# A change to a kernel

A Trainium2 kernel in Tile. Each change is traced through the code before it is run; then its result is given, and at the end why.

## The inputs

From the reference program:

~~~python
D_MODEL = 1024
BATCH = 1
SEQ = 512
DEPTH = 1
FOX_HEADS = 8
FOX_HEAD_DIM = 64
FOX_WIDTH = FOX_HEADS * FOX_HEAD_DIM
Q_BLOCK = 128
SSD_HEADS = 8
SSD_HEAD_DIM = 64
SSD_WIDTH = SSD_HEADS * SSD_HEAD_DIM
SSD_GROUPS = 2
SSD_STATE = 64
SSD_CONV = 4
SSD_CHUNK = 128
SSD_CONV_DIM = SSD_WIDTH + 2 * SSD_GROUPS * SSD_STATE
S5_GROUP = 16
S5_WIDTH = 512
S5_GROUPS = S5_WIDTH // S5_GROUP
S5_STATE = 64
D_FF = 2816
FFN_CONV = 3
N_BRANCH = 3
BRANCH_WIDTH = 512
ALPHA = (2 * DEPTH) ** 0.25
BETA = (8 * DEPTH) ** -0.25
LN_EPS = 1e-5
RMS_EPS = 1e-5
D_IN_PROJ = 3 * FOX_WIDTH + FOX_HEADS + SSD_WIDTH + SSD_CONV_DIM + SSD_HEADS + S5_WIDTH + N_BRANCH * D_MODEL
kernel_name = "fox_ssd_s5_gated_hybrid_deepnorm"
_first_inputs = setup_inputs
_narrow_inputs = setup_inputs
~~~

The reference program's inputs, by name, type and shape:

~~~text
x: float32 [1, 512, 1024]
w_in: float32 [1, 1024, 6416]
fox_f_bias: float32 [1, 8]
ssd_conv_w: float32 [1, 4, 768]
ssd_conv_b: float32 [1, 768]
ssd_dt_bias: float32 [1, 8]
ssd_a_log: float32 [1, 8]
ssd_d: float32 [1, 8]
ssd_norm_w: float32 [1, 512]
s5_a_re: float32 [1, 32, 64]
s5_a_im: float32 [1, 32, 64]
s5_b_re: float32 [1, 32, 64, 16]
s5_b_im: float32 [1, 32, 64, 16]
s5_c_re: float32 [1, 32, 16, 64]
s5_c_im: float32 [1, 32, 16, 64]
s5_log_step: float32 [1, 32]
s5_d: float32 [1, 512]
s5_w_glu: float32 [1, 512, 512]
s5_b_glu: float32 [1, 512]
w_branch: float32 [1, 3, 512, 1024]
b_gate: float32 [1, 3, 1024]
w_out: float32 [1, 1024, 1024]
ln1_g: float32 [1, 1024]
ln1_b: float32 [1, 1024]
ffn_w_up: float32 [1, 1024, 5632]
ffn_conv_w: float32 [1, 3, 5632]
ffn_conv_b: float32 [1, 5632]
ffn_w_down: float32 [1, 2816, 1024]
ln2_g: float32 [1, 1024]
ln2_b: float32 [1, 1024]
~~~

## The kernel

This version passes the check below. Parts that the changes do not touch are left out, as marked.

~~~python
from contextlib import ExitStack
import numpy as np
import concourse.bass as bass
import concourse.tile as tile
from concourse import mybir
from concourse._compat import with_exitstack
F32 = mybir.dt.float32
F32R = mybir.dt.float32r
I32 = mybir.dt.int32
AF = mybir.ActivationFunctionType
ALU = mybir.AluOpType
AX = mybir.AxisListType
P = 128
L = 512
D = 1024
KT = D // P
NB = L // P
H = 8
DFF = 2816
NF = DFF // P
ALPHA = 2.0 ** 0.25
EPS = 1e-5
BIG = 1e30
GELU_C = 0.7978845608028654
LOG1P = [2.0 / 1, 2.0 / 3, 2.0 / 5, 2.0 / 7, 2.0 / 9, 2.0 / 11, 2.0 / 13, 2.0 / 15]
TWO_PI_HI = 6.28125
TWO_PI_MID = 0.0019340515136718750
TWO_PI_LO = 1.2556659146e-06
INV_TWO_PI = 0.15915494309189535
MAGIC = 12582912.0
PI_SAFE = 3.1415925
EXP_LO, EXP_HI = -87.0, 88.0
LOG2E = 1.4426950408889634
LN2_HI, LN2_LO = 0.693359375, -2.12194440e-4
EXP_C = [1.0, 1.0, 1 / 2, 1 / 6, 1 / 24, 1 / 120, 1 / 720, 1 / 5040]
COLS = {}
_c = 0
for _n, _w in [("b_gate", 24), ("ssd_w", 24), ("ssd_b", 6), ("norm_w", 4), ("b_glu", 4),
               ("ln1_g", 8), ("ln1_b", 8), ("ffn_w", 132), ("ffn_b", 44),
               ("a_re", 32), ("a_im", 32), ("log_step", 32), ("sgn", 2), ("a_log", 8), ("ssd_d", 8)]:
    COLS[_n] = (_c, _c + _w)
    _c += _w
NCOLS = _c
NSLOT = 62
AHEAD = 3
ORDER = ("xbc0 xbc1 xbc2 xbc3 xbc4 z xbc5".split() + ["g"] * 8 + "v qk0 g g g qk1 g g g qk2 g g g qk3".split()
         + ["g"] * 7 + ["glu0", "glu1"])
DNLAG = 2
class Stream:
    def __init__(self, tc, raw, ring, ahead, plan, slots, keep):
        self.tc, self.nc, self.raw, self.ring, self.ahead = tc, tc.nc, raw, ring, ahead
        self.slots, self.keep = slots, keep
        self.plan, self.out, self.made, self.used = plan, [], 0, 0
    def prefetch(self, n):
        nc = self.nc
        while self.made < min(n, len(self.plan)):
            key, src = self.plan[self.made]
            w = self.raw.tile([P, 1024], F32, name="wraw", tag="wraw")
            if self.made:
                nc.sync.dma_start(out=w, in_=src)
            else:
                hi = self.ring.tile([P, 1024], F32R, name="whi", tag="whi")
                lo = self.ring.tile([P, 1024], F32R, name="wlo", tag="wlo")
                for hf in range(2):
                    h_ = slice(hf * 512, (hf + 1) * 512)
                    nc.sync.dma_start(out=w[:, h_], in_=src[:, h_])
                    nc.scalar.activation(hi[:, h_], w[:, h_], AF.Copy)
                    nc.vector.tensor_tensor(out=lo[:, h_], in0=w[:, h_], in1=hi[:, h_].bitcast(F32), op=ALU.subtract)
                    if not hf:
                        self.between()
                r = (hi, lo)
            if key in self.keep:
                r = []
                for hf in range(2):
                    hi, lo = (self.slots.tile([P, 512], F32R, name="wk" + c_, tag="s2") for c_ in "hl")
                    ws = w[:, hf * 512:(hf + 1) * 512]
                    nc.scalar.activation(hi, ws, AF.Copy)
                    nc.vector.tensor_tensor(out=lo, in0=ws, in1=hi.bitcast(F32), op=ALU.subtract)
                    r.append((hi, lo))
            elif self.made:
                hi = self.ring.tile([P, 1024], F32R, name="whi", tag="whi")
                lo = self.ring.tile([P, 1024], F32R, name="wlo", tag="wlo")
                nc.scalar.activation(hi, w, AF.Copy)
                nc.vector.tensor_tensor(out=lo, in0=w, in1=hi.bitcast(F32), op=ALU.subtract)
                r = (hi, lo)
            self.out.append(r)
            self.made += 1
    def get(self, *key):
        assert self.plan[self.used][0] == key, (self.plan[self.used][0], key)
        self.prefetch(self.used + 1 + self.ahead)
        self.used += 1
        return self.out[self.used - 1]
@with_exitstack
def hybrid_trunk_kernel(ctx: ExitStack, tc: tile.TileContext, a, out):
    nc = tc.nc
    pe, dve, act, pool, sp = nc.tensor, nc.vector, nc.scalar, nc.gpsimd, nc.sync
    const = ctx.enter_context(tc.tile_pool(name="const", bufs=1))
    rawp = ctx.enter_context(tc.tile_pool(name="rawp", bufs=2))
    ringp = ctx.enter_context(tc.tile_pool(name="ringp", bufs=4))
    accp = ctx.enter_context(tc.tile_pool(name="accp", bufs=4, space=bass.MemoryType.PSUM))
    psp = ctx.enter_context(tc.tile_pool(name="psp", bufs=4, space=bass.MemoryType.PSUM))
    tiny = ctx.enter_context(tc.tile_pool(name="tiny", bufs=1))
    xpool = ctx.enter_context(tc.tile_pool(name="xpool", bufs=4))
    half = ctx.enter_context(tc.tile_pool(name="half", bufs=NSLOT))
    def acc(shape=(P, 512)):
        return accp.tile(list(shape), F32, name="acc", tag="acc")
    def ps(shape=(P, 512)):
        return psp.tile(list(shape), F32, name="ps", tag="ps")
    def s2(shape, dt=F32, name="s2"):
        return half.tile(list(shape), dt, name=name, tag="s2")
    def pair(name):
        return s2([P, L], F32R, name=name + "h"), s2([P, L], F32R, name=name + "l")
    def x_tiles(name):
        t = [tuple(xpool.tile([P, 4, L], F32R, name=name + c_, tag="x8") for c_ in "hl") for _ in range(2)]
        return t, [(t[k // 4][0][:, k % 4, :], t[k // 4][1][:, k % 4, :]) for k in range(KT)]
    def small(shape, name, dt=F32):
        return const.tile(list(shape), dt, name=name, tag=name)
    def tmp(shape, name, bufs=2):
        return tiny.tile(list(shape), F32, name=name, tag=name, bufs=bufs)
    def tt(o, x, y, op, eng=None):
        (eng or dve).tensor_tensor(out=o, in0=x, in1=y, op=op)
    def ts(o, x, s1, op0, s2_=None, op1=None, eng=None):
        if op1 is None:
            (eng or dve).tensor_scalar(out=o, in0=x, scalar1=s1, scalar2=None, op0=op0)
        else:
            (eng or dve).tensor_scalar(out=o, in0=x, scalar1=s1, scalar2=s2_, op0=op0, op1=op1)
    def stt(o, x, s, y, op0, op1):
        dve.scalar_tensor_tensor(out=o, in0=x, scalar=s, in1=y, op0=op0, op1=op1)
    def split(hi, lo, x, scale=None):
        if scale is None:
            act.activation(hi, x, AF.Copy)
            tt(lo, x, hi.bitcast(F32), ALU.subtract)
        else:
            act.activation(hi, x, AF.Copy, scale=scale)
            stt(lo, x, scale, hi.bitcast(F32), ALU.mult, ALU.subtract)
    def mm3(o, w, x, first, last):
        pe.matmul(o, w[0], x[0], start=first, stop=False)
        pe.matmul(o, w[0], x[1], start=False, stop=False)
        pe.matmul(o, w[1], x[0], start=False, stop=last)
    def col(n, i, j=None):
        c0 = COLS[n][0]
        return cols[:, c0 + i:c0 + (i + 1 if j is None else j)]
    def last1(x):
        return x.rearrange("p (a o) -> p a o", o=1)
    plan = [(("u", j), a["w_u"][j]) for j in range(4)]
    gates = [(r, j) for j in reversed(range(KT)) for r in range(3)]
    def tiles_of(tok, gi):
        n_, j = tok.rstrip("0123456789"), int(tok.lstrip("abcdefghijklmnopqrstuvwxyz") or 0)
        if n_ in ("z", "v"):
            return [((n_, i), a["w_" + n_][i]) for i in range(4)]
        if n_ == "g":
            r, j = gates[gi]
            return [(("gate", r, j), a["w_gate"][8 * r + j])]
        return [((c_, j), a["w_" + c_][j]) for c_ in (n_ if n_ == "qk" else [n_])]
# ... lines 155 to 166 left out
    NR = 4
    keep = {("out", k) for k in range(KT)}
    plan += [(("dn", 1, i), a["w_dn"][1, i]) for i in range(NF // 2 - NR)]
    W = Stream(tc, rawp, ringp, AHEAD, plan, half, keep)
    _, xp = x_tiles("xt")
# ... lines 172 to 174 left out
    def load_x(k):
        xraw[k] = s2([P, L], name="xraw")
        sp.dma_start(out=xraw[k], in_=a["xT"][k])
# ... lines 178 to 184 left out
        sp.dma_start(out=fdw, in_=a["w_fd"])
        split(xp[0][0], xp[0][1], xraw[0])
        split(fd[:, :, 0:16], fd[:, :, 16:32], fdw)
    def second_x():
        load_x(1)
        split(xp[1][0], xp[1][1], xraw[1])
    W.between = second_x
# ... lines 192 to 198 left out
    ident = small([P, P], "ident")
    tri = small([P, P], "tri")
    def gemm_T(wid, consume):
        wh, wl = W.get(*wid)
        o = acc()
        for k in range(KT):
            s = slice(k * P, (k + 1) * P)
            mm3(o, (wh[:, s], wl[:, s]), xp[k], k == 0, k == KT - 1)
            if k == 3:
                yield
        with tc.high_priority():
            consume(o)
        yield
# ... lines 212 to 229 left out
    def fill_first():
# ... lines 231 to 255 left out
        sp.dma_start(out=tri, in_=a["tri"])
# ... lines 257 to 259 left out
        for j in range(4):
            u_consume(j, o[j])
        ts(hw, col("ssd_w", 0, 30), 0.5, ALU.mult)
        yield
    V = {}
    Wt = {}
    mhalf = small([P, 4], "mhalf")
    spl, cumt = small([P, 4, 16], "spl"), small([P, 4, 16], "cumt")
    ncumt = small([P, 4, 8], "ncumt")
    drc = tc.dram_tile([16, L], F32, name="drc")
    hw = small([P, 30], "hw")
    hbg, hb_gate = small([P, 4], "hbg"), small([P, 24], "hb_gate")
    def fd_task():
        fd_y = V.pop("fd_y")
        y_ps = ps([P, 4, 16])
        for b in range(NB):
            pe.matmul(y_ps[:, b, :], fd_y[:, b * P:(b + 1) * P], fdc[:, 3:19], start=True, stop=True)
        S64 = [P, 64]
        yk = tmp(S64, "fdyk", 1)
        dve.tensor_copy(yk, y_ps.rearrange("p a b -> p (a b)"))
        e_, s_, s2_, p_ = (tmp(S64, "fd" + c_, 1) for c_ in "espq")
        stt(e_, yk, -1.0, yk, ALU.mult, ALU.max)
        act.activation(e_, e_, AF.Exp, scale=-1.0)
        wd = small([P, 16], "wd")
        dve.memset(wd[:, 0:8], -1.0)
        act.activation(wd[:, 8:16], col("a_log", 0, 8), AF.Exp)
        ts(wd[:, 8:16], wd[:, 8:16], -1.0, ALU.mult)
        yield 1
        ts(s_, e_, 2.0, ALU.add)
        dve.reciprocal(s_, s_)
        tt(s_, s_, e_, ALU.mult)
        tt(s2_, s_, s_, ALU.mult)
        ts(p_, s2_, LOG1P[7], ALU.mult)
        for c_ in (6, 5, 4, 3, 2, 1):
            stt(p_, p_, LOG1P[c_], s2_, ALU.add, ALU.mult)
        stt(p_, p_, LOG1P[0], s_, ALU.add, ALU.mult)
        stt(spl.rearrange("p a b -> p (a b)"), yk, 0.0, p_, ALU.max, ALU.add)
        ld = small([P, 4, 16], "ld")
        tt(ld, spl, wd.rearrange("p (o a) -> p o a", o=1).to_broadcast([P, 4, 16]), ALU.mult)
        yield 2
        ld_ps = ps([16, L])
        for b in range(NB):
            pe.transpose(ld_ps[:, b * P:(b + 1) * P], ld[:, b, :], ident)
        ones = small([16, P], "ones")
        dve.memset(ones, 1.0)
        cum = s2([16, L], name="cum")
        init = None
        for b in range(NB):
            s = slice(b * P, (b + 1) * P)
            if b:
                init = tmp([16, 1], "cini", 4)
                tt(init, cum[:, b * P - 1:b * P], fdc[0:16, 2:3], ALU.mult)
            dve.tensor_tensor_scan(out=cum[:, s], data0=ones, data1=ld_ps[:, s],
                                   initial=init if b else 0.0, op0=ALU.mult, op1=ALU.add)
        yield 2
        sp.dma_start(out=drc, in_=cum)
        ct_ps = ps([P, 4, 16])
        for b in range(NB):
            pe.transpose(ct_ps[:, b, :], cum[:, b * P:(b + 1) * P], ident[0:16, 0:16])
        dve.tensor_copy(cumt, ct_ps)
        ts(ncumt, ct_ps[:, :, 0:8], -1.0, ALU.mult)
        ts(hbg, col("b_glu", 0, 4), 0.5, ALU.mult)
        ts(hb_gate, col("b_gate", 0, 24), 0.5, ALU.mult)
        V["cum"] = True
        yield 1
    G32 = [P, 32]
    SC = {}
    drg = tc.dram_tile([240, 4 * P], F32, name="drg")
    sg_neg, sg_pos = col("sgn", 0), col("sgn", 1)
    def exp_acc(o, x):
        k, r, p, keep = (tmp(G32, "ex" + c_, 1) for c_ in "krpm")
        ki = tiny.tile(G32, I32, name="exi", tag="exi", bufs=1)
        ts(keep, x, EXP_LO, ALU.is_ge)
        ts(r, x, EXP_LO, ALU.max, EXP_HI, ALU.min)
        ts(k, r, LOG2E, ALU.mult, MAGIC, ALU.add)
        ts(k, k, MAGIC, ALU.subtract)
        stt(r, k, -LN2_HI, r, ALU.mult, ALU.add)
        stt(r, k, -LN2_LO, r, ALU.mult, ALU.add)
        ts(p, r, EXP_C[7], ALU.mult)
        for j in (6, 5, 4, 3, 2, 1):
            stt(p, p, EXP_C[j], r, ALU.add, ALU.mult)
# ... lines 341 to 344 left out
        tt(o, p, ki.bitcast(F32), ALU.mult)
    def cmul(orr, oi, ar, ai, br, bi, shape, eng):
        t_ = s2([P, 4] + list(shape[1:]))
        t1, t2, t3, t4 = (t_[:, i] for i in range(4))
        tt(t1, ar, br, ALU.mult, eng)
        tt(t2, ai, bi, ALU.mult, eng)
        tt(t3, ar, bi, ALU.mult, eng)
        tt(t4, ai, br, ALU.mult, eng)
        tt(orr, t1, t2, ALU.subtract, eng)
        tt(oi, t3, t4, ALU.add, eng)
    raw = {}
    def s5_load():
        for n in ("b1", "b2", "c1", "c2"):
            raw[n] = s2([P, 32, 16], name="s5" + n)
            sp.dma_start(out=raw[n], in_=a["s5_" + n])
        SC["dsk"] = dsk = s2([P, 4, P], name="s5dsk")
        sp.dma_start(out=dsk[96:128], in_=a["s5_dskip"])
        zer = s2([112, 4 * P], name="zer")
        pool.memset(zer, 0.0)
        sp.dma_start(out=drg[128:240, :], in_=zer)
        yield 1
# ... lines 366 to 377 left out
        for c_ in (TWO_PI_HI, TWO_PI_MID, TWO_PI_LO):
# ... lines 379 to 405 left out
        def bc(x, n):
            return x.to_broadcast([P, 32, n])
# ... lines 408 to 434 left out
        def square():
            nonlocal ur, ui
            vr, vi = tmp(G32, "s5ur", 3), tmp(G32, "s5ui", 3)
            cmul(vr, vi, ur, ui, ur, ui, G32, pool)
            ur, ui = vr, vi
        ph = []
        for _ in range(3):
# ... lines 442 to 460 left out
    def s5_prep(qt):
        Tr, Ti, c1, c2, dsk = (SC[n] for n in ("Tr", "Ti", "c1", "c2", "dsk"))
        gr = slice(8 * qt, 8 * qt + 8)
        SH = [P, 4, 8, 16]
        def halves(name):
            return [s2(SH, name=name) for _ in range(2)]
        def outer(o, j0, x, y, eng):
            for v_ in range(2):
                g4 = slice(8 * qt + 4 * v_, 8 * qt + 4 * v_ + 4)
                def pw(t_):
                    return t_[:, g4, j0:j0 + 8].rearrange("p a (b o) -> p a b o", o=1).to_broadcast(SH)
                def ch(m):
                    return m[:, g4].rearrange("p a (o b) -> p a o b", o=1).to_broadcast(SH)
# ... lines 474 to 497 left out
        sp.dma_start(out=drg[0:128, P * qt:P * qt + P], in_=gsb.rearrange("p a c -> p (a c)"))
# ... lines 499 to 502 left out
        def lo8(m):
            return m[:, gr].rearrange("p g (o b) -> p g o b", o=1).to_broadcast(E8)
        def hi8(m):
            return m[:, gr].rearrange("p g (a o) -> p g a o", o=1).to_broadcast(E8)
# ... lines 507 to 520 left out
        for v_ in range(2):
            mt = s2([P, 8, 64], name="s5Mt")
            sp.dma_start(out=mt, in_=bass.AP(drg.tensor, drg.offset + P * qt + 64 * v_,
                                             [[4 * P, P], [16 * 4 * P, 8], [1, 64]]))
            mts.append(mt)
        om = halves("s5O")
        yield from outer(om, 0, c1, c2, dve)
# ... lines 528 to 536 left out
    def u_consume(qt, o):
        up = s2([P, 8, 64], name="up")
        act.copy(up.rearrange("p s c -> p c s"), o.rearrange("p (c s) -> p c s", s=8))
        dru = tc.dram_tile([P, 512], F32, name="dru%d" % qt)
        sp.dma_start(out=dru, in_=up.rearrange("p s c -> p (s c)"))
        s5u[qt] = dru
    def u_load(qt):
        uu = s2([P, 8, 64], name="s5U")
        src = s5u[qt].rearrange("(g h) (s c) -> s h g c", h=16, c=64)
        for s_ in range(8):
            sp.dma_start(out=uu[16 * s_:16 * s_ + 16], in_=src[s_])
        s5u[qt] = uu
    LOH, HIH = slice(0, 64), slice(64, 128)
    def s5_run(qt):
        while qt not in s5m:
            yield 1
        u_load(qt)
        yield 2
        mm_, it, om, er, ei, rho = s5m.pop(qt)
        uu = s5u.pop(qt)
        v = ps([P, 8, 64])
        for g in range(8):
            pe.matmul(v[:, g, :], it[g], uu[:, g, :], start=True, stop=True)
        yield 1
        vs = s2([P, 8, 64], name="s5V")
        act.copy(vs[LOH], v[HIH])
        act.copy(vs[HIH], v[LOH])
        w = s2([P, 8, 64], name="s5W")
        tt(w, v, er, ALU.mult)
        tt(vs, vs, ei, ALU.mult)
        tt(w, w, vs, ALU.add)
        sc = s2([P, 512], name="s5S")
        dve.tensor_tensor_scan(out=sc, data0=rho.rearrange("p a c -> p (a c)"), data1=w.rearrange("p a c -> p (a c)"),
                               initial=0.0, op0=ALU.mult, op1=ALU.add)
        yield 2
        sw = s2([P, 512], name="s5Sw")
        act.copy(sw[LOH], sc[HIH])
        act.copy(sw[HIH], sc[LOH])
        xx = s2([P, 8, 64], name="s5X")
        dve.memset(xx[:, :, 0:1], 0.0)
# ... lines 577 to 581 left out
        yield 4
        y = ps([P, 8, 64])
        for g in range(8):
            pe.matmul(y[:, g, :], mm_[g], uu[:, g, :], start=True, stop=False)
            pe.matmul(y[:, g, :], om[g], xx[:, g, :], start=False, stop=True)
        ysb = s2([P, 8, 64], name="s5Y")
        act.copy(ysb, y)
        yield 4
        dry = tc.dram_tile([P, 512], F32, name="dry%d" % qt)
        dst = dry.rearrange("(g h) (t c) -> t h g c", h=16, c=64)
        for t in range(8):
            sp.dma_start(out=dst[7 - t], in_=ysb[16 * t:16 * t + 16])
        yield 3
        yt = s2([P, 512], name="s5yt")
        sp.dma_start(out=yt, in_=dry)
        yield 3
        g1, g2 = s2([P, 512]), s2([P, 512], name="s5g2")
        act.activation(g1, yt, AF.Square)
        stt(g1, g1, 1.0 / 0.044715, yt, ALU.add, ALU.mult)
        yield 3
        act.activation(g1, g1, AF.Tanh, scale=GELU_C * 0.044715)
        gy = pair("gy")
        stt(g2, g1, 1.0, yt, ALU.add, ALU.mult)
        split(gy[0], gy[1], g2)
        s5y[qt] = (g2, gy)
        yield 1
    ycT = []
    def glu_unit(i):
        wh, wl = W.get("glu", i)
        for jj in range(2):
            j = 2 * i + jj
            o = acc()
            for k in range(4):
                s = slice((4 * jj + k) * P, (4 * jj + k + 1) * P)
                mm3(o, (wh[:, s], wl[:, s]), s5y[k][1], k == 0, k == 3)
            th = s2([P, L], name="gth")
            act.activation(th, o, AF.Tanh, scale=0.25, bias=hbg[:, j:j + 1])
            r = s2([P, L], name="yc")
            stt(r, th, 1.0, s5y[j][0], ALU.add, ALU.mult)
            rv = r.rearrange("p (s c) -> p c s", c=64)
            ycT.append(pair("yc"))
            hv, lv = (x_.rearrange("p (c s) -> p c s", s=8) for x_ in ycT[j])
            split(hv, lv, rv, 0.25)
            yield
    xbc, zt = {}, {}
    def xbc_consume(j):
        def f(o):
            c_ = s2([P, L], name="cv")
            act.activation(c_, o, AF.Identity, scale=hw[:, 4 * j + 3:4 * j + 4], bias=hw[:, 24 + j:25 + j])
            for d_ in (1, 2, 3):
                stt(c_[:, d_:], o[:, :L - d_], hw[:, 4 * j + 3 - d_:4 * j + 4 - d_], c_[:, d_:], ALU.mult, ALU.add)
            th = s2([P, L], name="cvt")
            act.activation(th, c_, AF.Tanh)
            r = s2([P, L], name="xbc")
            stt(r, th, 1.0, c_, ALU.add, ALU.mult)
            xbc[j] = r
        return f
    def z_consume(b, o):
        th = s2([P, L], name="zth")
        act.activation(th, o, AF.Tanh, scale=0.5)
        z_ = s2([P, L], name="z")
        stt(z_, th, 1.0, o, ALU.add, ALU.mult)
        zt[b] = z_
    yb_tok = {}
    st = {}
    S8 = [P, 8, 64]
    def b8(x, n=64):
        return last1(x).to_broadcast([P, 8, n])
    def ssd_chunk(c):
        t = slice(c * P, (c + 1) * P)
        arow = [s2([P, 4, P], name="arow") for _ in range(2)]
        for g in range(2):
            sp.dma_start(out=arow[g], in_=drc[8 + 4 * g:12 + 4 * g, t].rearrange("h (o l) -> o h l", o=1)
                         .broadcast_to([P, 4, P]))
        acs = cumt[:, c, 8:16]
        cbp = [ps([P, P]) for _ in range(2)]
        for g in range(2):
            r = slice(64 * g, 64 * g + 64)
            pe.matmul(cbp[g], xbc[4][r, t], xbc[5][r, t], start=True, stop=True)
        cbm = s2([P, 2, P], name="cbm")
        for g in range(2):
            tt(cbm[:, g, :], cbp[g], tri, ALU.mult)
        xps = ps([P, 4, P])
        for j in range(4):
            pe.transpose(xps[:, j, :], xbc[j][:, t], ident)
        xv = xps.rearrange("p a (b d) -> p (a b) d", d=64)
        xdt = s2(S8, name="xdt")
        tt(xdt, xv, b8(spl[:, c, 8:16]), ALU.mult)
        xd = s2(S8, name="xd")
        tt(xd, xv, b8(col("ssd_d", 0, 8)), ALU.mult)
        if c < NB - 1:
            bps = ps([P, P])
            pe.transpose(bps, xbc[4][:, t], ident)
            bsb = s2([P, P], name="bsb")
            act.copy(bsb, bps)
        yield 3
        df = []
        for g in range(2):
            d_ = s2([P, 4, P], name="df")
            for h in range(4):
                act.activation(d_[:, h, :], arow[g][:, h, :], AF.Relu, scale=-1.0,
                               bias=acs[:, 4 * g + h:4 * g + h + 1])
            act.activation(d_, d_, AF.Exp, scale=-1.0)
            df.append(d_)
            yield 1
        ea = tmp([P, 8], "ea")
        act.activation(ea, acs, AF.Exp)
        if c < NB - 1:
            de = tmp([P, 8], "de")
            for g in range(2):
# ... lines 692 to 698 left out
        for g in range(2):
            tt(df[g], df[g], cbm[:, g, :].rearrange("p (o l) -> p o l", o=1).to_broadcast([P, 4, P]), ALU.mult)
        if c < NB - 1:
            xde = s2(S8, name="xde")
            tt(xde, xdt, b8(de), ALU.mult)
        yield 3
        yp = ps([P, 8, 64])
        for h in range(8):
            pe.matmul(yp[:, h, :], df[h // 4][:, h % 4, :], xdt[:, h, :], start=True, stop=True)
        ysum = s2(S8, name="ysum")
        tt(ysum, yp, xd, ALU.add)
        if c:
            yo = [ps([P, 4, 64]) for _ in range(2)]
            for g in range(2):
                r = slice(64 * g, 64 * g + 64)
                pe.matmul(yo[g].rearrange("p a b -> p (a b)"), xbc[5][r, t],
                          st["s"][r].rearrange("p a b -> p (a b)"), start=True, stop=True)
            yof = s2(S8, name="yof")
            for g in range(2):
                h4 = slice(4 * g, 4 * g + 4)
                tt(yof[:, h4], yo[g], last1(ea[:, h4]).to_broadcast([P, 4, 64]), ALU.mult)
            tt(ysum, ysum, yof, ALU.add)
        if c < NB - 1:
            sps = ps([P, 4, 64])
            for g in range(2):
                r = slice(64 * g, 64 * g + 64)
                pe.matmul(sps[r].rearrange("p a b -> p (a b)"), bsb[:, r],
                          xde[:, 4 * g:4 * g + 4, :].rearrange("p a b -> p (a b)"), start=True, stop=True)
            ns = s2([P, 4, 64], name="st")
            if c == 0:
                dve.tensor_copy(ns, sps)
            else:
                so = s2([P, 4, 64], name="so")
                tt(so, st["s"], last1(cd).to_broadcast([P, 4, 64]), ALU.mult)
                tt(ns, so, sps, ALU.add)
            st["s"] = ns
        yz = s2(S8, name="yz")
        stt(yz.rearrange("p a b -> p (a b)"), ysum.rearrange("p a b -> p (a b)"), 0.5, zt[c], ALU.mult, ALU.mult)
        ss = tmp([P, 2], "ss")
        junk = s2([P, 256], name="junk")
        for g in range(2):
            act.activation(junk, yz[:, 4 * g:4 * g + 4, :].rearrange("p a b -> p (a b)"), AF.Square,
                           accum_out=ss[:, g:g + 1])
        yield 6
        ts(ss, ss, 1.0 / 256, ALU.mult, EPS, ALU.add, eng=pool)
        rs = tmp([P, 2], "rs")
        tt(rs, ss, mhalf[:, 0:2], ALU.pow, pool)
        yn = s2(S8, name="yn")
        for g in range(2):
            ts(yn[:, 4 * g:4 * g + 4, :], yz[:, 4 * g:4 * g + 4, :], rs[:, g:g + 1], ALU.mult)
        yb_tok[c] = yn
        yield 1
    ybT = []
    def yb_task():
        while len(yb_tok) < NB:
            yield 1
        for j in range(4):
            tp = ps([P, L])
            for b in range(NB):
                pe.transpose(tp[:, b * P:(b + 1) * P], yb_tok[b].rearrange("p a b -> p (a b)")[:, j * P:(j + 1) * P],
                             ident)
            r = s2([P, L], name="yT")
            act.activation(r, tp, AF.Copy, scale=col("norm_w", j))
            ybT.append(pair("yb"))
            split(ybT[j][0], ybT[j][1], r)
            if j % 2:
                yield 2
    qT, kT, vt = {}, {}, {}
    HD = (slice(0, 64), slice(64, 128))
    def q_consume(j):
        def f(o):
            for e, r in enumerate(HD):
                q_ = s2([P, L], F32R, name="qT")
                act.mul(q_[r], o[r], -0.125)
                stt(q_[HD[1 - e]], o[r], -0.125, q_[r].bitcast(F32), ALU.mult, ALU.subtract)
                qT[2 * j + e] = q_
        return f
    def k_consume(j):
        def f(o):
            for e, r in enumerate(HD):
                k_ = s2([P, L], F32R, name="kT")
                kl = s2([P, L], F32R, name="kl")
                for q in HD:
                    act.copy(k_[q], o[r])
                for q in (r, HD[1 - e]):
                    tt(kl[q], o[r], k_[r].bitcast(F32), ALU.subtract)
                kT[2 * j + e] = (k_, kl)
        return f
    def v_consume(b, o):
        vt[b] = s2([P, L], name="v")
        act.copy(vt[b], o)
    yaT = []
    fx = {}
    fox_units = [(h, i) for h in range(H) for i in range(NB)]
    def fox_rel(u):
        h, i = fox_units[u]
        n = (i + 1) * P
        rel = s2([P, n], name="rel")
        if i == 0:
            fx["row"] = s2([P, L], name="row")
            sp.dma_start(out=fx["row"], in_=drc[h:h + 1, :].broadcast_to([P, L]))
        act.activation(rel, fx["row"][:, 0:n], AF.Identity, bias=ncumt[:, i, h:h + 1])
        pool.affine_select(out=rel[:, i * P:n], in_=rel[:, i * P:n], pattern=[[-1, P]], compare_op=ALU.is_ge,
                           fill=BIG, base=0, channel_multiplier=1)
        fx["rel", u] = rel
    def fox_score(u):
        h, i = fox_units[u]
        n = (i + 1) * P
        sps = ps([P, n])
        for m in range(2):
            pe.matmul(sps, qT[h][:, i * P:n], kT[h][m][:, 0:n], start=(m == 0), stop=(m == 1))
        if i == 0:
            fx["sm", h] = tmp([P, 4], "sm", 3)
        sc = s2([P, n], name="sc")
        mn = tmp([P, 1], "mn", 5)
        dve.tensor_tensor_reduce(out=sc, in0=sps, in1=fx.pop(("rel", u)), scale=1.0, scalar=3e38,
                                 op0=ALU.add, op1=ALU.min, accum_out=mn)
        act.activation(sc, sc, AF.Exp, scale=-1.0, bias=mn, accum_out=fx["sm", h][:, i:i + 1])
        fx["sc", u] = sc
    def fox_tr(u):
        h, i = fox_units[u]
        n = (i + 1) * P
        sc = fx.pop(("sc", u))
        tp = ps([P, n])
        for b in range(i + 1):
            pe.transpose(tp[:, b * P:(b + 1) * P], sc[:, b * P:(b + 1) * P], ident)
        pt = s2([P, n], name="pt")
        act.copy(pt, tp)
        fx["pt", u] = pt
    def fox_pv(u):
        h, i = fox_units[u]
        if i == 0:
            fx["y", h] = ps([P, 4, 64])
        yp = fx["y", h]
        pt = fx.pop(("pt", u))
        for b in range(i + 1):
            pe.matmul(yp[:, i, :], pt[:, b * P:(b + 1) * P], vt[b][:, 64 * h:64 * h + 64],
                      start=(b == 0), stop=(b == i))
        if i == NB - 1:
            rc = tmp([P, 4], "rc")
            dve.reciprocal(rc, fx.pop(("sm", h)))
# ... lines 840 to 842 left out
    def fox_out(j):
        ya = fx.pop(("ya", j))
        tp = ps([P, L])
        for b in range(NB):
            pe.transpose(tp[:, b * P:(b + 1) * P], ya[:, b].rearrange("p a b -> p (a b)"), ident)
        yaT.append(pair("ya"))
        r = s2([P, L], name="yaf")
        act.copy(r, tp)
        split(yaT[j][0], yaT[j][1], r)
# ... lines 852 to 874 left out
    def gate_consume(r, j):
        def f(o):
            g = s2([P, L], name="gate")
            act.activation(g, o, AF.Tanh, scale=0.5, bias=hb_gate[:, 8 * r + j:8 * r + j + 1])
            if j < 2:
                gt[r, j] = g
            else:
                gt[r, j] = tc.dram_tile([P, L], F32, name="drt%d_%d" % (r, j))
                act.dma_start(out=gt[r, j], in_=g)
        return f
    def gates_load(i):
        for r in range(3):
            for j in (2 * i, 2 * i + 1):
                g = s2([P, L], name="gate")
                sp.dma_start(out=g, in_=gt[r, j])
                gt[r, j] = g
    def merge(i):
# ... lines 892 to 895 left out
        for r in range(3):
            wb = W.get("br", r, i)
            for jj in range(2):
                j = 2 * i + jj
                o = acc()
                for k in range(4):
                    s = slice((4 * jj + k) * P, (4 * jj + k + 1) * P)
                    mm3(o, (wb[0][:, s], wb[1][:, s]), ybr[r][k], k == 0, k == 3)
                g = gt.pop((r, j))
                stt(g, g, 1.0, o, ALU.add, ALU.mult)
                if r:
                    tt(g, g, m[jj], ALU.add, dve)
                m[jj] = g
        for jj in range(2):
            mT.append(pair("mT"))
            split(mT[2 * i + jj][0], mT[2 * i + jj][1], m[jj], 0.5)
    def fillers():
        yield from fill_first()
        gi = 0
        for tok in ORDER:
            n_, j = tok.rstrip("0123456789"), int(tok.lstrip("abcdefghijklmnopqrstuvwxyz") or 0)
            if n_ == "xbc":
                yield from gemm_T(("xbc", j), xbc_consume(j))
            elif n_ == "qk":
                yield from gemm_T(("q", j), q_consume(j))
# ... lines 921 to 924 left out
                yield from gemm_T(("gate", r, jj), gate_consume(r, jj))
            elif n_ == "glu":
                yield from glu_unit(j)
            else:
                yield from gemm_N(n_, z_consume if n_ == "z" else v_consume)
    def output_and_ffn():
        HS = [slice(0, 512), slice(512, 1024)]
        def bcast_row(nm):
            r = [s2([P, 512], name=nm) for _ in range(2)]
            for hf in range(2):
                sp.dma_start(out=r[hf], in_=a[nm][:, hf * 512:(hf + 1) * 512].broadcast_to([P, 512]))
            return r
        ln1g, ln1b = bcast_row("ln1_g"), bcast_row("ln1_b")
        x1g, x1T = x_tiles("x1T")
        drx = [tc.dram_tile([P, D], F32, name="drx%d" % b) for b in range(NB)]
        def bn(bs, hf, r):
            dve.bn_stats(out=bs[:, hf, :], in_=r)
        def norm_scalars(bs):
            mv = tmp([P, 2], "mv", 4)
            dve.bn_aggr(out=mv, in_=bs)
            rs = tmp([P, 1], "lrs", 4)
            ts(rs, mv[:, 1:2], EPS, ALU.add, eng=pool)
            tt(rs, rs, mhalf[:, 0:1], ALU.pow, pool)
            return mv[:, 0:1], rs
        def norm1(b, o):
            xr = [s2([P, 512], name="xr") for _ in range(2)]
            bs = tmp([P, 2, 6], "bs", 4)
            for hf in range(2):
                sp.dma_start(out=xr[hf], in_=a["x"][b * P:(b + 1) * P, HS[hf]])
            yield 3
            for hf in range(2):
                stt(xr[hf], xr[hf], ALPHA, o[hf], ALU.mult, ALU.add)
                bn(bs, hf, xr[hf])
            mean, rs = norm_scalars(bs)
            xh = [s2([P, 512], name="xh") for _ in range(2)]
            for hf in range(2):
                ts(xh[hf], xr[hf], mean, ALU.subtract, rs, ALU.mult)
            yield 9
            t = slice(b * P, (b + 1) * P)
            for hf in range(2):
                tp = ps([P, 4, P])
                for kk in range(4):
                    pe.transpose(tp[:, kk, :], xh[hf][:, kk * P:(kk + 1) * P], ident)
                f = s2([P, 4, P], name="x1f")
                for kk in range(4):
                    k = 4 * hf + kk
                    if kk % 2:
                        act.activation(f[:, kk, :], tp[:, kk, :], AF.Identity, scale=col("ln1_g", k),
                                       bias=col("ln1_b", k))
                    else:
                        ts(f[:, kk, :], tp[:, kk, :], col("ln1_g", k), ALU.mult, col("ln1_b", k), ALU.add)
                split(x1g[hf][0][:, :, t], x1g[hf][1][:, :, t], f)
            later.append((b, xh))
            yield 1
        later = []
        def affine1(b, xh):
            for hf in range(2):
                tt(xh[hf], xh[hf], ln1g[hf], ALU.mult, pool)
                tt(xh[hf], xh[hf], ln1b[hf], ALU.add, pool)
                sp.dma_start(out=drx[b][:, HS[hf]], in_=xh[hf])
        def out_block(b, wo):
            o = [acc() for _ in range(2)]
            t = slice(b * P, (b + 1) * P)
            for k in range(KT):
                if b == 0:
                    wo.append(W.get("out", k))
                mh, ml = mT[k][0][:, t], mT[k][1][:, t]
                for hf in range(2):
                    wh, wl = wo[k][hf]
                    pe.matmul(o[hf], mh, wh, start=(k == 0), stop=False)
                    pe.matmul(o[hf], mh, wl, start=False, stop=False)
                    pe.matmul(o[hf], ml, wh, start=False, stop=(k == KT - 1))
                yield
            return o
        def advance(g):
            if g is not None:
                if g[1] <= 1:
                    g[1] = next(g[0], 99)
                else:
                    g[1] -= 1
        wo, prev = [], None
        for b in range(NB):
            gen = out_block(b, wo)
            cur = None
            while True:
                try:
                    next(gen)
# ... lines 1012 to 1020 left out
        def conv3(o, ch):
            w0 = 3 * ch
            r = s2([P, L], name="cv3")
            act.activation(r, o, AF.Identity, scale=col("ffn_w", w0 + 2), bias=col("ffn_b", ch))
            for d_ in (1, 2):
                stt(r[:, d_:], o[:, :L - d_], col("ffn_w", w0 + 2 - d_), r[:, d_:], ALU.mult, ALU.add)
            return r
        def ffn_consume(j, ov, og):
            v_ = conv3(ov, j)
            g_ = conv3(og, NF + j)
            act.activation(g_, g_, AF.Silu)
            tt(v_, v_, g_, ALU.mult)
            hT[j] = pair("hT")
            split(hT[j][0], hT[j][1], v_)
        def up(o, wt, t, task=None):
            for k in range(KT):
                s = slice(k * P, (k + 1) * P)
                mm3(o[:, t], (wt[0][:, s], wt[1][:, s]), (x1T[k][0][:, t], x1T[k][1][:, t]), k == 0, k == KT - 1)
                if k % 2:
                    advance(task)
        def down1(o, hh, hl, wh, wl, k):
            pe.matmul(o, hh, wh, start=(k == 0), stop=False)
            pe.matmul(o, hh, wl, start=False, stop=False)
            pe.matmul(o, hl, wh, start=False, stop=(k == NF - 1))
        def down(banks, wt, i):
            for kk in range(2):
                k = 2 * i + kk
                for b in range(NB):
                    t = slice(b * P, (b + 1) * P)
                    for cs, o in banks[b]:
                        wh, wl = (w_[:, kk * 512 + cs.start:kk * 512 + cs.stop] for w_ in wt)
                        down1(o, hT[k][0][:, t], hT[k][1][:, t], wh, wl, k)
        first = [("val", 0), ("ffg", 0), ("val", 1), ("ffg", 1)]
        wt, o2 = [], []
        for n_ in first:
            wt.append(W.get(*n_))
            o2.append(acc())
            up(o2[-1], wt[-1], slice(0, 256), prev)
        while prev[1] < 99:
            advance(prev)
        for i in range(4):
            up(o2[i], wt[i], slice(256, L))
            if i % 2:
                ffn_consume(i // 2, o2[i - 1], o2[i])
        dn0 = None
        for j in range(2, NF):
            if later:
                affine1(*later.pop(0))
            ov = acc()
            up(ov, W.get("val", j), slice(0, L))
            og = acc()
            up(og, W.get("ffg", j), slice(0, L))
            ffn_consume(j, ov, og)
            if j % 2 and j >= 2 * DNLAG + 1:
                if dn0 is None:
                    dn0 = [[(slice(0, 512), ps())] for _ in range(NB)]
                i = j // 2 - DNLAG
                down(dn0, W.get("dn", 0, i), i)
        _, res = x_tiles("res")
        for i in range(NF // 2 - NR, NF // 2):
            w = rawp.tile([P, 1024], F32, name="wraw", tag="wraw")
            sp.dma_start(out=w, in_=a["w_dn"][1, i])
            for kk in range(2):
                r_ = res[2 * (i - NF // 2 + NR) + kk]
                split(r_[0], r_[1], w[:, HS[kk]])
        ln2g, ln2b = bcast_row("ln2_g"), bcast_row("ln2_b")
        for i in range(NF // 2 - DNLAG, NF // 2):
            down(dn0, W.get("dn", 0, i), i)
        QS = [slice(0, 256), slice(256, 512)]
        rr = []
        for b in range(NB):
            r = [s2([P, 512], name="r") for _ in range(2)]
            for hf in range(2):
                sp.dma_start(out=r[hf], in_=drx[b][:, HS[hf]])
            stt(r[0], r[0], ALPHA, dn0[b][0][1], ALU.mult, ALU.add)
            bs = tmp([P, 4, 6], "bs4", 4)
            for q_ in range(2):
                bn(bs, q_, r[0][:, QS[q_]])
            rr.append((r, bs))
        dn1 = [[(slice(0, 512), acc())] for _ in range(NB - 1)]
        dn1.append([(QS[0], acc((P, 256))), (QS[1], ps((P, 256)))])
        for i in range(NF // 2 - NR):
            down(dn1, W.get("dn", 1, i), i)
        for b in range(NB):
            t = slice(b * P, (b + 1) * P)
            r, bs = rr[b]
            for cs, o in dn1[b]:
                for k in range(NF - 2 * NR, NF):
                    wh, wl = (w_[:, cs] for w_ in res[k - NF + 2 * NR])
                    down1(o, hT[k][0][:, t], hT[k][1][:, t], wh, wl, k)
                stt(r[1][:, cs], r[1][:, cs], ALPHA, o, ALU.mult, ALU.add)
                for q_ in range(2):
                    if cs.start <= QS[q_].start < cs.stop:
                        bn(bs, 2 + q_, r[1][:, QS[q_]])
            mean, rs = norm_scalars(bs)
            for hf in range(2):
                stt(r[hf], r[hf], mean, ln2g[hf], ALU.subtract, ALU.mult)
            for hf in range(2):
                for q_ in (QS if b == NB - 1 else [HS[0]]):
                    stt(r[hf][:, q_], r[hf][:, q_], rs, ln2b[hf][:, q_], ALU.mult, ALU.add)
                    sp.dma_start(out=out[b * P:(b + 1) * P, hf * 512 + q_.start:hf * 512 + q_.stop], in_=r[hf][:, q_])
    def memsets():
        pool.memset(mhalf, -0.5)
        yield 1
    tasks = [(0, memsets()), (9, fd_task()), (2, s5_load()), (5, s5_const())]
    tasks += [(14 + 11 * qt, s5_prep(qt)) for qt in range(4)]
    tasks += [(14, s5_run(qt)) for qt in range(4)]
    tasks += [(31 + 9 * c, ssd_chunk(c)) for c in range(NB)]
    tasks += [(60, yb_task()), (57, fox_task())]
    def drive(fill, tasks):
        live = [[u, g] for u, g in tasks]
        unit = 0
        for _ in fill:
# ... lines 1134 to 1154 left out
def _tiles_t(w, c0, n):
    k = w.shape[0] // P
    return w[:, c0:c0 + n * P].reshape(k, P, n, P).transpose(2, 1, 0, 3).reshape(n, P, k * P)
def _tiles_n(w, c0):
    n = w.shape[0] // 256
    return w[:, c0:c0 + 512].reshape(n, 2, P, 512).transpose(0, 2, 1, 3).reshape(n, P, 1024)
def _pairs(w):
    n = w.shape[1] // 256
    return w.reshape(4, P, n, 2, P).transpose(2, 1, 3, 0, 4).reshape(n, P, 1024)
def _cols(v):
    return v.reshape(-1, P).T
# ... lines 1166 to 1185 left out
    dn = g["ffn_w_down"][0]
# ... lines 1187 to 1197 left out
    def dup(m):
        return np.concatenate([m.T, m.T], axis=0)
    def stack(re, im):
        return c(np.concatenate([re.transpose(1, 0, 2), im.transpose(1, 0, 2)], axis=0))
# ... lines 1202 to 1231 left out
def kernel(**inputs):
    import concourse.bacc as bacc
    from concourse.bass_utils import run_bass_kernel_spmd
    nc = bacc.Bacc("TRN2", target_bir_lowering=False, num_devices=1)
    arrays = layout(inputs)
    aps = {k: nc.dram_tensor(k, v.shape, mybir.dt.from_np(v.dtype), kind="ExternalInput").ap()
           for k, v in arrays.items()}
    out = nc.dram_tensor("out", (L, D), F32, kind="ExternalOutput").ap()
    with tile.TileContext(nc) as tc:
        hybrid_trunk_kernel(tc, aps, out)
    r = run_bass_kernel_spmd(nc, [arrays], core_ids=[0])
    return r.results[0]["out"].reshape(1, L, D)
~~~

## The check

Each version is built for the chip and then run in the instruction-level simulator with its race detector on. The run must end, and the outputs must be finite and agree with the reference within bounds. A version can fail by a data race, a semaphore race, a deadlock, NaN or inf, wrong values, a read of memory that it has not written, or a refusal by the build. The simulator fills memory that was never written with NaN and refuses most reads of bytes that still belong to an earlier tile. Tile gives a tile its slot at its first write; tiles of one tag take their slots in the order in which the code first writes them, while other ready work may be reordered; a deadlock over slots is found when the kernel is built. The race detector takes semaphore waits and drains, with what follows from them, as order. Queue order serves between TensorE's matmuls and transposes, except in the row-tile case below; on another engine it does not order a compute instruction's write after an earlier compute instruction's read, whatever the distance. It also counts as data races, when nothing orders them, two engines on one PSUM bank and 32-partition quadrant, reads included; two matmuls from different row tiles of one tiling mode into one bank and quadrant; and two Pool instructions in which different Q7 cores both read or both write the same 16 partitions, the cores being counted from each operand's start partition. A wait on an engine's compute instruction covers its earlier compute instructions. Most reads of SBUF or PSUM bytes last written under another tensor's name are refused, padding included.

## Change 1, to the kernel above

~~~diff
--- before.py
+++ after.py
@@ -41,7 +41,7 @@
     COLS[_n] = (_c, _c + _w)
     _c += _w
 NCOLS = _c
-NSLOT = 62
+NSLOT = 58
 AHEAD = 3
 ORDER = ("xbc0 xbc1 xbc2 xbc3 xbc4 z xbc5".split() + ["g"] * 8 + "v qk0 g g g qk1 g g g qk2 g g g qk3".split()
          + ["g"] * 7 + ["glu0", "glu1"])
@@ -96,7 +96,7 @@
     pe, dve, act, pool, sp = nc.tensor, nc.vector, nc.scalar, nc.gpsimd, nc.sync
     const = ctx.enter_context(tc.tile_pool(name="const", bufs=1))
     rawp = ctx.enter_context(tc.tile_pool(name="rawp", bufs=2))
-    ringp = ctx.enter_context(tc.tile_pool(name="ringp", bufs=4))
+    ringp = ctx.enter_context(tc.tile_pool(name="ringp", bufs=5))
     accp = ctx.enter_context(tc.tile_pool(name="accp", bufs=4, space=bass.MemoryType.PSUM))
     psp = ctx.enter_context(tc.tile_pool(name="psp", bufs=4, space=bass.MemoryType.PSUM))
     tiny = ctx.enter_context(tc.tile_pool(name="tiny", bufs=1))
@@ -296,7 +296,7 @@
         stt(spl.rearrange("p a b -> p (a b)"), yk, 0.0, p_, ALU.max, ALU.add)
         ld = small([P, 4, 16], "ld")
         tt(ld, spl, wd.rearrange("p (o a) -> p o a", o=1).to_broadcast([P, 4, 16]), ALU.mult)
-        yield 2
+        yield 5
         ld_ps = ps([16, L])
         for b in range(NB):
             pe.transpose(ld_ps[:, b * P:(b + 1) * P], ld[:, b, :], ident)
@@ -561,6 +561,7 @@
         vs = s2([P, 8, 64], name="s5V")
         act.copy(vs[LOH], v[HIH])
         act.copy(vs[HIH], v[LOH])
+        yield 1
         w = s2([P, 8, 64], name="s5W")
         tt(w, v, er, ALU.mult)
         tt(vs, vs, ei, ALU.mult)
@@ -596,10 +597,11 @@
         sp.dma_start(out=yt, in_=dry)
         yield 3
         g1, g2 = s2([P, 512]), s2([P, 512], name="s5g2")
-        act.activation(g1, yt, AF.Square)
-        stt(g1, g1, 1.0 / 0.044715, yt, ALU.add, ALU.mult)
-        yield 3
-        act.activation(g1, g1, AF.Tanh, scale=GELU_C * 0.044715)
+        tt(g1, yt, yt, ALU.mult, pool)
+        ts(g1, g1, 0.044715, ALU.mult, 1.0, ALU.add, eng=pool)
+        tt(g1, g1, yt, ALU.mult, pool)
+        yield 6
+        act.activation(g1, g1, AF.Tanh, scale=GELU_C)
         gy = pair("gy")
         stt(g2, g1, 1.0, yt, ALU.add, ALU.mult)
         split(gy[0], gy[1], g2)
@@ -632,9 +634,18 @@
                 stt(c_[:, d_:], o[:, :L - d_], hw[:, 4 * j + 3 - d_:4 * j + 4 - d_], c_[:, d_:], ALU.mult, ALU.add)
             th = s2([P, L], name="cvt")
             act.activation(th, c_, AF.Tanh)
-            r = s2([P, L], name="xbc")
-            stt(r, th, 1.0, c_, ALU.add, ALU.mult)
-            xbc[j] = r
+            if j < 5:
+                xbc[j] = s2([P, L], name="xbc")
+                stt(xbc[j], th, 1.0, c_, ALU.add, ALU.mult)
+                return
+            xbc[j] = [s2([P, 2, 2, P], name="xbc") for _ in range(2)]
+            for i, r in enumerate(xbc[j]):
+                pool.memset(r, 0.0)
+                for g in range(2):
+                    q = slice(64 * g, 64 * g + 64)
+                    h_ = slice(256 * i, 256 * i + 256)
+                    stt(r[q, :, g, :], th[q, h_].rearrange("p (a b) -> p a b", b=P), 1.0,
+                        c_[q, h_].rearrange("p (a b) -> p a b", b=P), ALU.add, ALU.mult)
         return f
     def z_consume(b, o):
         th = s2([P, L], name="zth")
@@ -654,13 +665,15 @@
             sp.dma_start(out=arow[g], in_=drc[8 + 4 * g:12 + 4 * g, t].rearrange("h (o l) -> o h l", o=1)
                          .broadcast_to([P, 4, P]))
         acs = cumt[:, c, 8:16]
-        cbp = [ps([P, P]) for _ in range(2)]
-        for g in range(2):
-            r = slice(64 * g, 64 * g + 64)
-            pe.matmul(cbp[g], xbc[4][r, t], xbc[5][r, t], start=True, stop=True)
+        cbp = ps([P, 3, P])
+        pe.matmul(cbp[:, 0:2, :].rearrange("p a b -> p (a b)"), xbc[4][:, t],
+                  xbc[5][c // 2][:, c % 2].rearrange("p a b -> p (a b)"), start=True, stop=True)
+        if c < NB - 1:
+            pe.transpose(cbp[:, 2, :], xbc[4][:, t], ident)
+            bsb = s2([P, P], name="bsb")
+            act.copy(bsb, cbp[:, 2, :])
         cbm = s2([P, 2, P], name="cbm")
-        for g in range(2):
-            tt(cbm[:, g, :], cbp[g], tri, ALU.mult)
+        tt(cbm, cbp[:, 0:2, :], tri.rearrange("p (o l) -> p o l", o=1).to_broadcast([P, 2, P]), ALU.mult)
         xps = ps([P, 4, P])
         for j in range(4):
             pe.transpose(xps[:, j, :], xbc[j][:, t], ident)
@@ -669,11 +682,6 @@
         tt(xdt, xv, b8(spl[:, c, 8:16]), ALU.mult)
         xd = s2(S8, name="xd")
         tt(xd, xv, b8(col("ssd_d", 0, 8)), ALU.mult)
-        if c < NB - 1:
-            bps = ps([P, P])
-            pe.transpose(bps, xbc[4][:, t], ident)
-            bsb = s2([P, P], name="bsb")
-            act.copy(bsb, bps)
         yield 3
         df = []
         for g in range(2):
@@ -708,15 +716,12 @@
         ysum = s2(S8, name="ysum")
         tt(ysum, yp, xd, ALU.add)
         if c:
-            yo = [ps([P, 4, 64]) for _ in range(2)]
+            yo = ps(S8)
             for g in range(2):
-                r = slice(64 * g, 64 * g + 64)
-                pe.matmul(yo[g].rearrange("p a b -> p (a b)"), xbc[5][r, t],
-                          st["s"][r].rearrange("p a b -> p (a b)"), start=True, stop=True)
+                pe.matmul(yo[:, 4 * g:4 * g + 4].rearrange("p a b -> p (a b)"), xbc[5][c // 2][:, c % 2, g],
+                          st["s"].rearrange("p a b -> p (a b)"), start=True, stop=True)
             yof = s2(S8, name="yof")
-            for g in range(2):
-                h4 = slice(4 * g, 4 * g + 4)
-                tt(yof[:, h4], yo[g], last1(ea[:, h4]).to_broadcast([P, 4, 64]), ALU.mult)
+            tt(yof, yo, b8(ea), ALU.mult)
             tt(ysum, ysum, yof, ALU.add)
         if c < NB - 1:
             sps = ps([P, 4, 64])
@@ -795,9 +800,11 @@
         n = (i + 1) * P
         rel = s2([P, n], name="rel")
         if i == 0:
-            fx["row"] = s2([P, L], name="row")
-            sp.dma_start(out=fx["row"], in_=drc[h:h + 1, :].broadcast_to([P, L]))
-        act.activation(rel, fx["row"][:, 0:n], AF.Identity, bias=ncumt[:, i, h:h + 1])
+            for h_ in ([0, 1] if h == 0 else [h + 1]):
+                if h_ < H:
+                    fx["row", h_] = s2([P, L], name="row")
+                    sp.dma_start(out=fx["row", h_], in_=drc[h_:h_ + 1, :].broadcast_to([P, L]))
+        act.activation(rel, fx["row", h][:, 0:n], AF.Identity, bias=ncumt[:, i, h:h + 1])
         pool.affine_select(out=rel[:, i * P:n], in_=rel[:, i * P:n], pattern=[[-1, P]], compare_op=ALU.is_ge,
                            fill=BIG, base=0, channel_multiplier=1)
         fx["rel", u] = rel
@@ -934,7 +941,6 @@
             for hf in range(2):
                 sp.dma_start(out=r[hf], in_=a[nm][:, hf * 512:(hf + 1) * 512].broadcast_to([P, 512]))
             return r
-        ln1g, ln1b = bcast_row("ln1_g"), bcast_row("ln1_b")
         x1g, x1T = x_tiles("x1T")
         drx = [tc.dram_tile([P, D], F32, name="drx%d" % b) for b in range(NB)]
         def bn(bs, hf, r):
@@ -974,14 +980,9 @@
                     else:
                         ts(f[:, kk, :], tp[:, kk, :], col("ln1_g", k), ALU.mult, col("ln1_b", k), ALU.add)
                 split(x1g[hf][0][:, :, t], x1g[hf][1][:, :, t], f)
-            later.append((b, xh))
+            for hf in range(2):
+                sp.dma_start(out=drx[b][:, HS[hf]], in_=xh[hf])
             yield 1
-        later = []
-        def affine1(b, xh):
-            for hf in range(2):
-                tt(xh[hf], xh[hf], ln1g[hf], ALU.mult, pool)
-                tt(xh[hf], xh[hf], ln1b[hf], ALU.add, pool)
-                sp.dma_start(out=drx[b][:, HS[hf]], in_=xh[hf])
         def out_block(b, wo):
             o = [acc() for _ in range(2)]
             t = slice(b * P, (b + 1) * P)
@@ -1064,8 +1065,6 @@
                 ffn_consume(i // 2, o2[i - 1], o2[i])
         dn0 = None
         for j in range(2, NF):
-            if later:
-                affine1(*later.pop(0))
             ov = acc()
             up(ov, W.get("val", j), slice(0, L))
             og = acc()
@@ -1084,19 +1083,25 @@
                 r_ = res[2 * (i - NF // 2 + NR) + kk]
                 split(r_[0], r_[1], w[:, HS[kk]])
         ln2g, ln2b = bcast_row("ln2_g"), bcast_row("ln2_b")
-        for i in range(NF // 2 - DNLAG, NF // 2):
-            down(dn0, W.get("dn", 0, i), i)
-        QS = [slice(0, 256), slice(256, 512)]
+        ln1g, ln1b = bcast_row("ln1_g"), bcast_row("ln1_b")
         rr = []
         for b in range(NB):
             r = [s2([P, 512], name="r") for _ in range(2)]
             for hf in range(2):
                 sp.dma_start(out=r[hf], in_=drx[b][:, HS[hf]])
+                tt(r[hf], r[hf], ln1g[hf], ALU.mult, pool)
+                tt(r[hf], r[hf], ln1b[hf], ALU.add, pool)
+            rr.append(r)
+        for i in range(NF // 2 - DNLAG, NF // 2):
+            down(dn0, W.get("dn", 0, i), i)
+        QS = [slice(0, 256), slice(256, 512)]
+        for b in range(NB):
+            r = rr[b]
             stt(r[0], r[0], ALPHA, dn0[b][0][1], ALU.mult, ALU.add)
             bs = tmp([P, 4, 6], "bs4", 4)
             for q_ in range(2):
                 bn(bs, q_, r[0][:, QS[q_]])
-            rr.append((r, bs))
+            rr[b] = (r, bs)
         dn1 = [[(slice(0, 512), acc())] for _ in range(NB - 1)]
         dn1.append([(QS[0], acc((P, 256))), (QS[1], ps((P, 256)))])
         for i in range(NF // 2 - NR):
~~~

### Trace

1. The diff, in order.
- `NSLOT` 62 to 58 (tag `s2`); `ringp` 4 to 5 (tags `whi`, `wlo`).
- `fd_task`: one `yield 2` becomes `yield 5`.
- `s5_run`: a new `yield 1` between `vs` and `w`; the GELU polynomial moves to Pool.
- `xbc_consume`: channel block 5 becomes two zero-padded `[P,2,2,P]` tiles.
- `ssd_chunk`: `cbp` is one PSUM tile `[P,3,P]` that also holds the transpose; `yo` is one tile.
- `fox_rel`: rows keyed by head, fetched one head ahead.
- `affine1` removed; the affine moves to the reload from `drx`, `ln1g`/`ln1b` load late, and `rr` fills in two loops.

2. Space. An `s2` slot is sized by its largest tile, 512 fp32 = 2048 bytes; `[P,2,2,P]` is also 512 fp32. Four slots fewer give back 8192 bytes per partition. One more `whi` and one more `wlo` take 2 × 4096 = 8192 bytes. The net is 0, so SBUF fits exactly as before. PSUM: `[P,3,P]` is 1536 bytes and `ps(S8)` is 2048, one bank each, with four buffers unchanged.

3. `fd_task` delay. Segments ran at about units 9, 10, 12, 14 and now run at 9, 10, 15, 17. Does a reader of `drc`, `cumt`, `ncumt` or `hb_gate` now come first in code? `ssd_chunk(0)` starts at 31 and `fox_task` at 57. The first gate follows `xbc0`..`xbc4` (two yields each, 10), `z`, `xbc5` (2) and its own mid yield: 13 units plus those of `z` and `fill_first`, which yields at least once. `fill_first`, `gemm_N` and `drive` are partly left out. Only four further units are needed, and `V.pop("fd_y")` at unit 9 must already find the value that the opening work produces, before `xbc0`'s end. Nothing printed shows an early read.

4. The new `yield 1` in `s5_run`. `v` already lived across one yield; now it lives across two, its last reader being `tt(w, v, er, ALU.mult)`. Can `psp` lock? One possible cycle is an `s2` tile written earlier in code than `w` from a `ps` tile that has no slot. The other printed `ps` tile held across steps is `fx["y", h]`; `cbp`, `xps`, `y` and `ld_ps` are read in the segment that fills them. The preparations start 11 units apart, so one `v` is typical. Some of the four slots keep turning over; no printed cycle.

5. GELU. Old: ((y² + 1/0.044715)·y), Tanh scale C·0.044715. New: (0.044715·y² + 1)·y, scale C. Equal. `yt` and `g1` are SBUF, start at partition 0 and span 128 partitions, so each Q7 core touches only its own 16, and no PSUM operand reaches Pool. The final `stt(g2, g1, 1.0, yt, ...)` still sees the Tanh result.

6. Block 5. For i=0, `h_` is 0:256, and g=0 writes `r[0:64, :, 0, :]`, shape [64,2,128], from `th[0:64, 0:256]` viewed as (a b) with b=128; g=1 writes `r[64:128, :, 1, :]`. For i=1, `h_` is 256:512. All inputs of one `stt` start on the same partition (0 or 64), so no mixed-quadrant pair arises. Are the other halves unwritten? `pool.memset(r, 0.0)` covers every byte under the same tile, and the DVE write overlaps it, which yields a tracked dependency. No NaN.

7. `cbp`. Chunk c reads `xbc[5][c // 2][:, c % 2]`: c=0 gives (0,0), c=1 (0,1), c=3 (1,1), matching `t`. The moving operand is 128 × 256; column 128g+l is nonzero only in rows 64g..64g+63, so the K=128 product equals the old per-group one. N=256 fits a bank. The transpose then writes columns 256..383 of the same bank: does its start erase the first product? As the Trainium skill states, `first_mm` clears bits, not data, and that group is already closed; data stays. ACT reads `cbp[:, 2, :]` while DVE reads `cbp[:, 0:2, :]`: one bank, two engines, which would count as a conflict. Both views belong to one PSUM tile, and same-bank accesses by different engines within a tensor are serialized with semaphores. `tri` viewed `[P,1,P]` broadcasts to `[P,2,P]`; the op has one PSUM input. At c=3 the transpose is skipped, and `bsb` is read only under the same `c < NB - 1`.

8. `yo`. lhsT is `[P,P]` with zeros in the other group's rows; rhs is all of `st["s"]`, `[P,256]`. Is every state row written? `sps[r]` is written for r=0:64 and 64:128 before `ns`. Finite times zero gives zero. g=0 fills columns 0:256 and g=1 columns 256:512 with both groups closed, so the second start harms nothing. `b8(ea)` is `[P,8,64]`, head 4g+h as before. Lines 692 to 698 are left out; nothing printed uses `xbc[5]` elsewhere.

9. Fox rows. At (0,0) rows 0 and 1 are fetched; at (1,0) row 2; at (6,0) row 7; at (7,0) `h_`=8 fails `h_ < H`. Each `fx["row", h]` exists before its read. One more slot stays live for this.

10. Layer norm 1. `drx` now holds the normalized value; on reload `tt(r, r, ln1g)` then `ln1b` on Pool gives x1 before `stt(r[0], ..., ALPHA, dn0...)`. `r[1]` gets the same before its later `stt`. The store of `xh` precedes the reload in code, because `while prev[1] < 99: advance(prev)` finishes the last block. The values agree, and `QS` is defined before use.

11. Slots at the end. Live: `hT` 22 pairs = 44, `ln2` 4, `ln1` 4, `r` 8, total 60 against 58. Is that a deadlock? The last two `r` tiles (b=3) must wait. What frees slots? `down(dn1, ..., 0)` is the last reader of `hT[0]`. It needs `dn0` finished, its accumulators, its weights, and one `ps` bank for `ps((P, 256))`. That bank comes from `stt(r[0], ..., dn0[0])` for b=0, whose `r` has a slot (44+4+4+2 = 54). With `AHEAD` 3, the get of ("dn",0,8) already requests up to ("dn",1,0), so that weight load stands ahead of the `r` loads in code. The other dn1 accumulators use `acc` banks. After k=0 the pair `hT[0]` is released, and r for b=3 gets two slots. No cycle.

12. Slots elsewhere. At the projection out: `mT` 16 plus kept `out` 8 × 4 = 32 make 48; formerly `ln1` 4 and up to eight lingering `xh` came on top, and both are gone, so 58 is easier there. In the middle phase, block 5 and the row each take one slot more while four are lost. That live set depends on `drive`, `fox_task`, `s5_const` and `s5_prep`, partly left out, and cannot be totalled; a shortage usually costs waiting.

13. Weighing. Values, PSUM sharing, initialization and space close. The riskiest new access is the shared bank of `cbp`, read by ACT and DVE, closed by its being one tile. The remaining doubt is a slot deadlock in the middle phase; the printed end-phase excess resolves through `down(dn1, W.get("dn", 1, i), i)`. The forecast is a pass.

Verdict before the run: it passes the check (chance of passing: 77 in 100).

### Result

The version passed the check. It also gave the right result on a Trainium2 chip.

## Why change 1 passed

A near version failed with a data race:

~~~text
PsumBankConflict: PSUM bank conflict (core 0): PE WRITE(ps_1193) and the earlier PE WRITE(ps_1193) both use PSUM bank 7, partitions 0-31, and nothing orders them: the earlier instruction is PE instruction #437 and engine PE is only synchronized with PE instructions through #388. PSUM collision: two Tensor Engine matmuls from different row tiles (stationary operands at SBUF partitions 0 and 64, tiling mode 64x128) write the same PSUM bank quadrant (partitions 0-127 and 0-127) without ordering. The PE array runs different row tiles of one tiling mode concurrently; on trn2 this is NRT error 1004 (PSUM_COLLISION) at 4 or more fp32 columns per matmul and silently wrong sums at 1-2 columns.
[cut]
~~~

From that version to this one:

~~~diff
--- before.py
+++ after.py
@@ -635,7 +635,16 @@
             th = s2([P, L], name="cvt")
             act.activation(th, c_, AF.Tanh)
-            r = s2([P, L], name="xbc")
-            stt(r, th, 1.0, c_, ALU.add, ALU.mult)
-            xbc[j] = r
+            if j < 5:
+                xbc[j] = s2([P, L], name="xbc")
+                stt(xbc[j], th, 1.0, c_, ALU.add, ALU.mult)
+                return
+            xbc[j] = [s2([P, 2, 2, P], name="xbc") for _ in range(2)]
+            for i, r in enumerate(xbc[j]):
+                pool.memset(r, 0.0)
+                for g in range(2):
+                    q = slice(64 * g, 64 * g + 64)
+                    h_ = slice(256 * i, 256 * i + 256)
+                    stt(r[q, :, g, :], th[q, h_].rearrange("p (a b) -> p a b", b=P), 1.0,
+                        c_[q, h_].rearrange("p (a b) -> p a b", b=P), ALU.add, ALU.mult)
         return f
     def z_consume(b, o):
@@ -658,7 +667,6 @@
         acs = cumt[:, c, 8:16]
         cbp = ps([P, 3, P])
-        for g in range(2):
-            r = slice(64 * g, 64 * g + 64)
-            pe.matmul(cbp[:, g, :], xbc[4][r, t], xbc[5][r, t], start=True, stop=True)
+        pe.matmul(cbp[:, 0:2, :].rearrange("p a b -> p (a b)"), xbc[4][:, t],
+                  xbc[5][c // 2][:, c % 2].rearrange("p a b -> p (a b)"), start=True, stop=True)
         if c < NB - 1:
             pe.transpose(cbp[:, 2, :], xbc[4][:, t], ident)
@@ -711,7 +719,6 @@
             yo = ps(S8)
             for g in range(2):
-                r = slice(64 * g, 64 * g + 64)
-                pe.matmul(yo[:, 4 * g:4 * g + 4].rearrange("p a b -> p (a b)"), xbc[5][r, t],
-                          st["s"][r].rearrange("p a b -> p (a b)"), start=True, stop=True)
+                pe.matmul(yo[:, 4 * g:4 * g + 4].rearrange("p a b -> p (a b)"), xbc[5][c // 2][:, c % 2, g],
+                          st["s"].rearrange("p a b -> p (a b)"), start=True, stop=True)
             yof = s2(S8, name="yof")
             tt(yof, yo, b8(ea), ALU.mult)
~~~

The change packs both groups' products into one bank: `cbp = ps([P, 3, P])` and `yo = ps(S8)`. The kernel before it took operands from partitions 0 and 64 too, but was protected by one PSUM tile per group: `cbp = [ps([P, P]) for _ in range(2)]` and `yo = [ps([P, 4, 64]) for _ in range(2)]`.

The near version kept the half-partition operands and shared the bank: `pe.matmul(cbp[:, g, :], xbc[4][r, t], xbc[5][r, t], ...)`, and likewise for `yo` with `xbc[5][r, t]`. The message gives the rule: stationary operands at SBUF partitions 0 and 64, tiling mode 64x128, both writing bank 7, with nothing ordering the two. The check and the Trainium skill's PSUM page say the same of different row tiles. The message names only `ps_1193`; `cbp` is likely, since chunk 0 has no `yo`.

Here every such matmul takes all 128 partitions: `xbc[4][:, t]` as the stationary operand of one matmul into `cbp`, and `xbc[5][c // 2][:, c % 2, g]` for `yo`. No two row tiles remain, so TensorE queue order serves. `pool.memset(r, 0.0)` makes the other group's rows add zero, so the sums stay right.

The trace in hindsight. The forecast was right, but the closing risk was another one. Steps 7 and 8 hold the deciding facts, "the K=128 product equals the old per-group one" and the `[P,P]` stationary operand, yet use them only for values; step 8 rests `yo` on "both groups closed", and neither step asks about row tiles.

Step 13 is false in "The riskiest new access is the shared bank of `cbp`, read by ACT and DVE": the near version failed on two PE writes to one bank, and full-partition operands close that.

The recounts hold: 8192 bytes each way, 60 against 58 slots, 48 slots at the out projection. Steps 3, 4 and 12 rested partly on left-out lines; the result settles their doubts about early reads and slot deadlock.

To carry over. When matmuls whose stationary operands start at SBUF partitions 0 and 64 are moved into one PSUM bank, check whether they are still different row tiles; zero-padding the operand to all 128 partitions removes the conflict and keeps the sums.
